# A change to a kernel

A Trainium2 kernel in raw Bass. Each change is traced through the code before it is run; then its result is given, and at the end why.

## The inputs

From the reference program:

~~~python
D_MODEL = 2048
BATCH = 1
SEQ = 256
DEPTH = 1
CHUNK = 64
N_BRANCH = 4
BRANCH_WIDTH = D_MODEL // 2
POOL_WIDTH = BRANCH_WIDTH
POOL_WINDOWS = (2, 4, 8, 16)
POOL_GROUP = POOL_WIDTH // len(POOL_WINDOWS)
SSD_INNER = BRANCH_WIDTH
SSD_HEADDIM = 64
SSD_HEADS = SSD_INNER // SSD_HEADDIM
SSD_STATE = 128
SSD_GROUPS = 4
SSD_HPG = SSD_HEADS // SSD_GROUPS
SSD_CONV = 4
SSD_CONV_DIM = SSD_INNER + 2 * SSD_GROUPS * SSD_STATE
SSD_NORM_GROUPS = SSD_GROUPS
HGRN_KDIM = 128
HGRN_HEADS = BRANCH_WIDTH // HGRN_KDIM
HGRN_VDIM = BRANCH_WIDTH // HGRN_HEADS
HGRN_KEY_WIDTH = HGRN_HEADS * HGRN_KDIM
HGRN_VAL_WIDTH = HGRN_HEADS * HGRN_VDIM
MEM_TOKENS = 256
MEM_HEADS = 4
MEM_WIDTH = BRANCH_WIDTH
MEM_HEAD_DIM = MEM_WIDTH // MEM_HEADS
IN_SPLITS = (POOL_WIDTH, SSD_INNER, SSD_CONV_DIM, SSD_HEADS,
             HGRN_KEY_WIDTH, HGRN_KEY_WIDTH, HGRN_VAL_WIDTH, HGRN_VAL_WIDTH,
             MEM_WIDTH, N_BRANCH * D_MODEL)
IN_COLS = sum(IN_SPLITS)
N_EXPERTS = 64
~~~

The reference program's inputs, by name, type and shape:

~~~text
x: float32 [1, 256, 2048]
mem: float32 [1, 256, 2048]
w_in: float32 [1, 2048, 17424]
conv_w: float32 [1, 4, 2048]
conv_b: float32 [1, 2048]
dt_bias: float32 [1, 16]
a_log: float32 [1, 16]
d_skip: float32 [1, 16]
ssd_norm: float32 [1, 1024]
pool_w: float32 [1, 4, 256, 256]
pool_scale: float32 [1, 1024]
hgrn_lb: float32 [1, 1024]
hgrn_norm: float32 [1, 128]
w_mem_kv: float32 [1, 2048, 2048]
w_branch: float32 [1, 4, 1024, 2048]
w_o: float32 [1, 2048, 2048]
ln1_g: float32 [1, 2048]
ln1_b: float32 [1, 2048]
w_router: float32 [1, 2048, 64]
router_bias: float32 [1, 64]
w_exp_gate: float32 [1, 64, 2048, 256]
w_exp_up: float32 [1, 64, 2048, 256]
w_exp_down: float32 [1, 64, 256, 2048]
w_sh_gate: float32 [1, 2048, 256]
w_sh_up: float32 [1, 2048, 256]
w_sh_down: float32 [1, 256, 2048]
ln2_g: float32 [1, 2048]
ln2_b: float32 [1, 2048]
~~~

## The kernel

This version passes the check below. Parts that the changes do not touch are left out, as marked.

~~~python
import concourse.bass as bass
from concourse import mybir
from concourse.alu_op_type import AluOpType as ALU
f32 = mybir.dt.float32
f32r = mybir.dt.float32r
i32 = mybir.dt.int32
u8 = mybir.dt.uint8
ACT = mybir.ActivationFunctionType
AX = mybir.AxisListType
P = 128
D = 2048
S = 256
TT = S // P
KT = D // P
PARTS = 4
UK, UC = 8, 256
HALVES = 9
QMEM, POOL, FGT, QRY, XS, BC, OGATE, VAL, ZG = range(HALVES)
UP = 2 * HALVES
DBLK = D // UC
UM = 12
WC = 512
WK = 4
WBLK = D // WC
UW = 24
OUT_ORDER = ((0, 0), (0, 1), (0, 2), (1, 0), (1, 1), (1, 2), (0, 3), (1, 3),
             (2, 0), (2, 1), (2, 2), (2, 3), (3, 0), (3, 1), (3, 2), (3, 3))
N_X = 4
N_KV = 16
N_P0 = N_X + N_KV
N_M0 = N_P0 + PARTS * UP
N_O0 = N_M0 + DBLK * UM
N_S0 = N_O0 + 2 * DBLK
N_D0 = N_S0 + 4
N_UNITS = N_D0 + 2
LAST = (("o", 0), ("o", 1), ("o", 2), ("o", 3), ("o", 4), ("o", 5), ("s", 0), ("o", 6), ("o", 7), ("s", 1), ("o", 8),
        ("o", 9), ("s", 2), ("o", 10), ("o", 11), ("s", 3), ("o", 12), ("o", 13), ("o", 14), ("o", 15), ("d", 0), ("d", 1))
AT = {w: N_O0 + i for i, w in enumerate(LAST)}
START = 1
RAW, SPLIT = 3, 2
E = 64
TOPK, GROUPS, TOPG = 8, 8, 4
PAIRS = E // 2
CAP = 64
ROUTED_SCALE = 2.5
MASK_SCORE = -1e4
FE = 256
ALPHA = 2.0 ** 0.25
EPS = 1e-5
LEVELS = 9
NP = 28
QUADS = PAIRS // 2
Q4 = 4 * CAP
def build_trunk(nc, units, params, hnorm, wdt, dtb, alog, poolm, poolw, xtok, lnp, wrt, rbias, wgu, wd, out):
    base = 16512
    def at(name, kb, shape, dt=f32):
        return nc.alloc_sbuf_tensor_at(name, shape, dt, offset=base + int(kb * 1024))
# ... lines 58 to 65 left out
    before = at("before", 89.5, [P, P])
# ... lines 67 to 81 left out
    def tmp(name, shape, dt=f32, start=144):
        n = 1
        for d in shape[1:]:
            n *= d
        t = at(name, start + tok[0], shape, dt)
        tok[0] += (n * 4 + 31) // 32 * 32 / 1024
        assert start + tok[0] <= 207.8, (name, tok[0])
        return t
    poolmix = tmp("poolmix", [P, TT, S])
    poolwt = tmp("poolwt", [P, 2, UC])
    upool = tmp("upool", [P, TT, UC])
    dpool = tmp("dpool", [P, 2, S])
    qm = tmp("qm", [P, 2, S])
    vm = tmp("vm", [P, 2, UC])
    prob = tmp("prob", [P, TT, S])
    probT = tmp("probT", [P, 2, S])
    fgate = tmp("fgate", [P, 2 * S])
    fr = tmp("fr", [P, 2, S])
    kk = tmp("kk", [P, 2, S])
    qq = tmp("qq", [P, 2, S])
    blk = [fgate, tmp("blk2", [P, S])] + [tmp(f"blk{2 ** j}", [P, S >> (j - 1)]) for j in range(2, 8)]
    att = tmp("att", [P, 2 * TT, P])
    attx = tmp("attx", [P, 2, P])
    vh = tmp("vh", [P, TT, UC])
    gs = tmp("gs", [P, 2, S])
    th = tmp("th", [P, 2, S])
    up = tmp("up", [P, 4, 3 + S])
    cv = tmp("cv", [P, 4, S])
    tc = tmp("tc", [P, 4, S])
    xt = tmp("xt", [P, TT, UC])
    dec = tmp("dec", [P, 3, 4, P])
    ta = tmp("ta", [P, 3, 4, P])
    cbm = tmp("cbm", [P, 3, P])
    osq, rh, rs = th[:, :, :].rearrange("p a b -> p (a b)"), kk[:, :, :].rearrange("p a b -> p (a b)"), blk[1]
    zs, yss = fr, qq
    wdt_raw = at("wdt_raw", 176, [P, KT * 16])
    wdt_st = at("wdt_split", 177, [P, KT, 2, 16], f32r)
    wdt_hi, wdt_lo = wdt_st[:, :, 0, :], wdt_st[:, :, 1, :]
    dtbias = at("dtbias", 179, [P, 32])
    aneg = at("aneg", 179.25, [P, 32])
    dts = at("dts", 179.5, [P, 8, 32])
    xi = at("xi", 181, [P, 2 * P], i32)
    xf = at("xf", 182, [P, 3, P])
    N_CONST = 14
    yhi = [at(f"yhi{n}", o, [P, UK, S], f32r) for n, o in enumerate((96, 144, 160, 176))]
    ylo = [at(f"ylo{n}", o + 8, [P, UK, S], f32r) for n, o in enumerate((96, 144, 160, 176))]
    ghi = at("merged_hi", 112, [P, KT, S], f32r)
    glo = at("merged_lo", 128, [P, KT, S], f32r)
    sig = at("sig", 192, [P, 2, TT, WC])
    macc = at("macc", 200, [P, TT, WC])
    mtmp = at("mtmp", 204, [P, WC])
    htok = at("h", 144, [P, TT, D])
    lng = [at("ln1_gain", 96, [P, D]), at("ln2_gain", 0, [P, D])]
    lnb = [at("ln1_bias", 104, [P, D]), at("ln2_bias", 8, [P, D])]
    bns = at("bns", 204, [P, TT, 4, 6])
    bna = at("bna", 204.25, [P, TT, 2])
    bnr = at("bnr", 204.5, [P, TT, 4])
    wrt_raw = at("wrt_raw", 192, [P, KT, E])
    hhi = at("hhi", 112, [P, KT, S], f32r)
    hlo = at("hlo", 128, [P, KT, S], f32r)
    hT = at("hT", 128, [P, KT, S])
    s_hi = [at(f"s_hi{j}", (0, 16, 160, 176)[j], [P, UK * UC], f32r) for j in range(4)]
    s_lo = [at(f"s_lo{j}", (8, 24, 168, 184)[j], [P, UK * UC], f32r) for j in range(4)]
    sth = at("sth", 112, [P, 2 * S])
    sact = at("sact", 114, [P, 2 * S])
    shi = at("shi", 116, [P, 2, S], f32r)
    slo = at("slo", 118, [P, 2, S], f32r)
    EE = [P, TT, E]
    score, choice, masked, repl, sel, wsel, rtmp = (at(f"router{j}", 90.5 + j * 0.5, EE) for j in range(7))
    gmax = at("gmax", 94, [P, TT, GROUPS, 8])
    gsum = at("gsum", 200, [P, TT, GROUPS])
    gcmp = at("gcmp", 200.25, [P, TT, GROUPS, GROUPS])
    gcmp2 = at("gcmp2", 200.75, [P, TT, GROUPS, GROUPS])
    gmask = at("gmask", 201.25, [P, TT, GROUPS])
    gpen = at("gpen", 201.5, [P, TT, GROUPS])
    top8 = at("top8", 201.75, [P, TT, 8])
    wsum = at("wsum", 202, [P, TT, 2])
    rbias_t = at("router_bias", 95.25, [P, E])
    glt = at("group_before", 95, [P, GROUPS, GROUPS])
    acc = [at("acc0", 32, [P, D]), at("acc1", 192, [P, D])]
    tok_hi = at("h_tok_hi", 96, [P, TT, D], f32r)
    tok_lo = at("h_tok_lo", 144, [P, TT, D], f32r)
    EP = E + 8
    rank = at("rank", 205.5, [P, TT, EP])
    wgt = at("wgt", 206.25, [P, TT, EP])
    slots = at("slots", 94.75, [P, CAP])
    rounds = at("rounds", 207.25, [P, 1], i32)
    rcnt = at("rcnt", 207.3125, [P, 4])
    wgu_t = [at(f"wgu{c}", (0, 16, 160, 176)[c], [P, 2, 4, 2 * FE]) for c in range(4)]
    wd_t = [at("wd0", 128, [P, 2, D]), at("wd1", 112, [P, 2, D])]
    xg = [at(f"xg{j}", 40 + 16 * j, [P, KT, Q4]) for j in range(2)]
    yehi = at("ye_hi", 72, [P, D], f32r)
    yelo = at("ye_lo", 80, [P, D], f32r)
    pick = at("pick", 200, [P, TT, 4, CAP], f32r)
    pickw = at("pickw", 202, [P, TT, 2, CAP])
    pickT = at("pickT", 203, [P, TT, P], f32r)
    eth = at("eth", 90.5, [P, FE])
    eact = at("eact", 91.5, [P, FE])
    eactT = at("eactT", 92.5, [P, 2, P])
    pickwT = at("pickwT", 93.5, [P, TT * P])
    wslot = at("wslot", 207.5, [P, 1])
    bank = [nc.alloc_psum_tensor(f"bank{b}", [P, 512], f32) for b in range(8)]
    def sem(name):
        return nc.alloc_semaphore(name)
    raw_full = [sem(f"raw_full{s}") for s in range(RAW)]
    hi_done, lo_done, unit_used = sem("hi_done"), sem("lo_done"), sem("unit_used")
    par_in, const_ok, dt_in = sem("par_in"), sem("const_ok"), sem("dt_in")
    mem_read = sem("mem_read")
    lb_e, lb_x = sem("lb_ready"), sem("lb_exp")
    NH = 8
    def cnt(i, per, k):
        return i * per + k
    FIRST = ((mhi, mlo, 0), 0, (mhi, mlo, 1), 1, (xhi, xlo, 0), (xhi, xlo, 1))
    def half_count(p, h):
        return p * UP + (N_KV + 2 * h)
    def dense(pe, n, u, out_bank, act_hi, act_lo, kofs, first, last, tokens_stationary):
        hi, lo = whi[u % SPLIT], wlo[u % SPLIT]
        pe.wait_ge(lo_done, n + 1)
        m = None
        for t in range(2):
            for k in range(UK):
                wh, wl = (w[:, k * UC:(k + 1) * UC] for w in (hi, lo))
                xh, xl = act_hi[:, kofs + k, :], act_lo[:, kofs + k, :]
                for j, (w, x) in enumerate(((wh, xh), (wh, xl), (wl, xh))):
                    if tokens_stationary:
                        lhsT, rhs = x[:, t * P:(t + 1) * P], w
                    else:
                        lhsT, rhs = w[:, t * P:(t + 1) * P], x
                    m = nc.tensor.matmul(out_bank[:, t * UC:(t + 1) * UC], lhsT, rhs,
                                         start=first and t == 0 and k == 0 and j == 0,
                                         stop=last and k == UK - 1 and j == 2, skip_group_check=True)
        m.then_inc(unit_used, 1)
        return m
    def dense_wide(pe, n, u, banks, act_hi, act_lo, kofs, first, last):
        hi, lo = whi[u % SPLIT], wlo[u % SPLIT]
        pe.wait_ge(lo_done, n + 1)
        m = None
        for t in range(TT):
            for k in range(WK):
                wh, wl = (w[:, k * WC:(k + 1) * WC] for w in (hi, lo))
                xh, xl = (x[:, kofs + k, t * P:(t + 1) * P] for x in (act_hi, act_lo))
                for j, (x, w) in enumerate(((xh, wh), (xh, wl), (xl, wh))):
                    m = nc.tensor.matmul(banks[t][:, :], x, w, start=first and k == 0 and j == 0,
                                         stop=last and k == WK - 1 and j == 2)
        m.then_inc(unit_used, 1)
        return m
    names = ("u_ok pmix_in pw_in dp_ps dp_ok yp_ps yp_ok qm_ok vm_ok sc_ps nmx_ok p_ok pn_ok pt_ps pt_ok cx_ps cx_ok "
             "f_exp kk_ok qt_ok lev_ps lev_ok lev_k x_ps x_ok vh_ok gt_ok gs_ok o_ps osq_ok oss_ps ovar_ok osd_ok yh_ok "
             "up_ok cv_ok tc_ok xc_ok xtp_ps xt_ok cb_ps cb_ok ta_ok dec_ps dec_ok g_ok y_ps tz_ok y1_ok ysq_ok "
             "yss_ps yvar_ok ysd_ok ys_ok vch").split()
    s = {n: sem("part_" + n) for n in names}
    dt_ps, dt_e, dt_l, dt_a, dt_w = sem("dt_ps"), sem("dt_e"), sem("dt_l"), sem("dt_a"), sem("dt_w")
    upz = sem("up_zeroed")
    dt_chain = sem("dt_chain")
    mg = {n: sem("merge_" + n) for n in "y0_hi y0_lo y1_hi y1_lo y2_hi y2_lo y3_hi y3_lo gate_ok mul_ok block_ok ch sum_ok tr_ps hi_ok".split()}
    og = {n: sem("out_" + n) for n in
         "x_in res_ok ln_in stats_ok sd_ok nrm_ok scaled_ok tr_ps ht_ok hi_ok lo_ok ln_ch w_in".split()}
    rt = {n: sem("router_" + n) for n in "ps exp_ok sel_ok rk_ps ch rounds_ok ready".split()}
    tk = {n: sem("tokens_" + n) for n in "alpha_ok hi_ok lo_ok".split()}
    sh = {n: sem("shared_" + n) for n in "th_ok a_ok hi_ok lo_ok acc_ok ch dps".split()}
    ex = {n: sem("expert_" + n) for n in
         "gu_free wslot_ok y_split pick_ok pickw_ok ga_ps xg_act xg_dve gu_ps th_ok a_ok ch at_ps at_ok pt_ps pt_ok y_ps y_ok "
         "sc_ps acc_ok zero round_end out_ok g2 d_free".split()}
    gu_full = [sem(f"expert_gu_full{c}") for c in range(4)]
    d_full = [sem(f"expert_d_full{c}") for c in range(2)]
    VC = 35
    def unit_wait(i, per, b, u):
        assert per % RAW == 0
        return (i * (per // RAW) + (b + u) // RAW + 1) * 16
    blkctx = nc.Block()
    block = blkctx.__enter__()
    @block.sync
    def _(sp):
        for u in range(RAW):
            sp.dma_start(raw[u][:, :], units[u]).then_inc(raw_full[u], 16)
        sp.dma_start(wdt_raw[:, :], wdt).then_inc(dt_in, 16)
        sp.dma_start(par[:, :, :], params).then_inc(par_in, 16)
        sp.dma_start(hnw[:, 0:1], hnorm).then_inc(par_in, 16)
        sp.dma_start(dtbias[:, :], dtb).then_inc(par_in, 16)
        sp.dma_start(aneg[:, :], alog).then_inc(par_in, 16)
        with sp.Fori(1, N_UNITS // RAW) as r:
            for u in range(RAW):
                sp.wait_ge(hi_done, r * RAW + (u + 1 - RAW))
                sp.wait_ge(lo_done, r * RAW + (u + 1 - RAW))
                sp.dma_start(raw[u][:, :], units[r * RAW + u]).then_inc(raw_full[u], 16)
        def load_down(pair, it):
            for c in range(2):
                if it is not None:
                    sp.wait_ge(ex["d_free"] if c == 0 else ex["y_ps"], (it if c == 0 else it * 4) + START)
                elif c == 1:
                    sp.wait_ge(sh["dps"], 8)
                sp.dma_start(wd_t[c][:, :, :], wd[pair, c]).then_inc(d_full[c], 16)
        def load_pair(it, pair):
            for c in range(4):
                sp.wait_ge(ex["gu_free"], it * 4 + (c - 3) + START)
                sp.dma_start(wgu_t[c][:, :, :, :], wgu[pair, c]).then_inc(gu_full[c], 16)
            load_down(pair, it)
        for c in range(4):
            sp.wait_ge(unit_used, N_S0 + c + 1 - N_X)
            sp.dma_start(wgu_t[c][:, :, :, :], wgu[0, c]).then_inc(gu_full[c], 16)
        load_down(0, None)
        sp.wait_ge(rt["rounds_ok"], 1)
        with sp.Fori(1, PAIRS) as pair:
            load_pair(pair, pair)
        n_rounds = sp.value_load(rounds[0:1, 0:1], min_val=1, max_val=4)
        with sp.If(n_rounds > 1):
            with sp.Fori(1, n_rounds) as b:
                with sp.Fori(0, PAIRS) as pair:
                    load_pair(b * PAIRS + pair, pair)
        sp.wait_ge(ex["gu_free"], n_rounds * (4 * PAIRS) + START)
        sp.dma_start(lng[1][:, :], lnp[2].partition_broadcast(P)).then_inc(ex["g2"], 16)
        sp.dma_start(lnb[1][:, :], lnp[3].partition_broadcast(P)).then_inc(ex["g2"], 16)
        for t in range(TT):
            for c in range(2):
                sp.wait_ge(og["scaled_ok"], 4 * TT + t * 4 + c * 2 + 2)
                sl = slice(c * 1024, (c + 1) * 1024)
                sp.dma_start(out[t * P:(t + 1) * P, sl], acc[t][:, sl]).then_inc(ex["out_ok"], 16)
        sp.wait_ge(ex["out_ok"], 32 * TT)
    started = [s[n] for n in "cv_ok cx_ps dec_ps dp_ps gs_ok kk_ok o_ps oss_ps p_ok pt_ps sc_ps vh_ok x_ok x_ps y1_ok "
                             "y_ps yh_ok yp_ps ys_ok yss_ps".split()]
    started += [mg[n] for n in "block_ok gate_ok mul_ok".split()] + [og["res_ok"]]
    started += [ex[n] for n in "a_ok acc_ok at_ps d_free ga_ps gu_free pt_ok pt_ps xg_act xg_dve y_ok y_ps y_split".split()]
    @block.gpsimd
    def _(pool):
        for one in started:
            pool.sem_inc(one, START)
        chain = [0]
        def link(ins):
            chain[0] += 1
            ins.then_inc(const_ok, 1)
            pool.wait_ge(const_ok, chain[0])
        link(nc.gpsimd.memset(ones[:, :], 1.0))
        link(nc.gpsimd.memset(ident[:, :], 0.0))
        link(nc.gpsimd.memset(quart[:, :, :], 0.25))
        link(nc.gpsimd.affine_select(out=ident[:, :], in_=ident[:, :], compare_op=ALU.not_equal, fill=1.0, base=0,
                                     pattern=[[-1, P]], channel_multiplier=1))
        link(nc.gpsimd.affine_select(out=later[:, :], in_=ones[:, :], compare_op=ALU.is_gt, fill=0.0, base=0,
                                     pattern=[[-1, P]], channel_multiplier=1))
        link(nc.gpsimd.affine_select(out=upto[:, :], in_=ones[:, :], compare_op=ALU.is_ge, fill=0.0, base=0,
                                     pattern=[[1, P]], channel_multiplier=-1))
        link(nc.gpsimd.affine_select(out=before[:, :], in_=ones[:, :], compare_op=ALU.is_gt, fill=0.0, base=0,
                                     pattern=[[1, P]], channel_multiplier=-1))
        for b in (0, 2):
            link(nc.gpsimd.affine_select(out=quart[:, b, :], in_=quart[:, b, :], compare_op=ALU.is_ge, fill=0.0,
                                         base=0, pattern=[[1, P]], channel_multiplier=-1))
        link(nc.gpsimd.iota(xi[:, 0:P], [[1, P]], base=0, channel_multiplier=0))
        link(nc.gpsimd.iota(xi[:, P:2 * P], [[0, P]], base=0, channel_multiplier=1))
        link(nc.gpsimd.iota(slots[:, :], [[1, CAP]], base=0, channel_multiplier=0, allow_small_or_imprecise_dtypes=True))
        link(nc.gpsimd.memset(glt[:, :, :], 1.0))
        link(nc.gpsimd.affine_select(out=glt[:, :, :], in_=glt[:, :, :], compare_op=ALU.is_gt, fill=0.0, base=0,
                                     pattern=[[1, GROUPS], [-1, GROUPS]], channel_multiplier=0))
        assert chain[0] == N_CONST
        with pool.Fori(0, PARTS) as p:
            pool.wait_ge(s["cx_ps"], p + START)
            pool.wait_ge(mem_read, NH)
            pool.wait_ge(unit_used, 2 * NH)
            nc.gpsimd.tensor_copy(vm[:, :, :], vmem[:, bass.ds(p, 1), :, :].rearrange("p o t c -> p (o t) c"))\
                .then_inc(s["vm_ok"], 1)
        pool.dma_start(rbias_t[:, :], rbias.partition_broadcast(P)).then_inc(og["w_in"], 16)
        pool.wait_ge(unit_used, N_M0 + (WBLK - 1) * UW + 12 - N_X)
        for t in range(TT):
            pool.dma_start(htok[:, t, :], xtok[t * P:(t + 1) * P, :]).then_inc(og["x_in"], 16)
        pool.wait_ge(mg["block_ok"], 2 * WBLK + START)
        pool.wait_ge(unit_used, N_O0 - N_X)
        pool.dma_start(wrt_raw[:, :, :], wrt).then_inc(og["w_in"], 16)
        pool.dma_start(lng[0][:, :], lnp[0].partition_broadcast(P)).then_inc(og["ln_in"], 16)
        pool.dma_start(lnb[0][:, :], lnp[1].partition_broadcast(P)).then_inc(og["ln_in"], 16)
    @block.tensor
    def _(pe):
        def dt_mm():
            pe.wait_ge(dt_w, 2)
            pe.wait_ge(lo_done, len(FIRST))
            for t in range(TT):
                for k in range(KT):
                    sl = slice(t * P, (t + 1) * P)
                    nc.tensor.matmul(bank[7][:, 32 * t:32 * t + 32], xhi[:, k, sl],
                                     wdt_st[:, k, :, :].rearrange("p a h -> p (a h)"), start=k == 0, stop=False,
                                     skip_group_check=True)
                    m = nc.tensor.matmul(bank[7][:, 32 * t:32 * t + 16], xlo[:, k, sl], wdt_hi[:, k, :], start=False,
                                         stop=k == KT - 1, skip_group_check=True)
            m.then_inc(dt_ps, 1)
        for h in range(NH):
            if h >= 3:
                pe.wait_ge(mem_read, h - 2)
            for j in range(2):
                n = N_X + 2 * h + j
                dense(pe, n if h else 2 * j + 1, n, bank[h % 3], mhi, mlo, UK * j, j == 0, j == 1, h >= 4)
            if h == 2:
# ... lines 370 to 403 left out
            def mm(o, a, b, start=True, stop=True, **kw):
                return nc.tensor.matmul(o, a, b, start=start, stop=stop, **kw)
# ... lines 406 to 550 left out
        def merge_turn(b):
            pe.wait_ge(mg["sum_ok"], b + 1)
            for i in range(2):
                for k in range(2):
                    for t in range(TT):
                        m = nc.tensor.transpose(bank[6 + i][:, k * S + t * P:k * S + (t + 1) * P],
                                                macc[:, t, (2 * i + k) * P:(2 * i + k + 1) * P], ident[:, :])
                m.then_inc(mg["tr_ps"], 1)
# ... lines 559 to 574 left out
        def turn(k2):
            b = bank[3 + k2 % 4]
            pe.wait_ge(og["scaled_ok"], (k2 // 2 + 1) * TT)
            if k2 >= 4:
                pe.wait_ge(og["hi_ok"], k2 - 3)
            for j in range(2):
                for t in range(TT):
                    k = 2 * k2 + j
                    mi = nc.tensor.transpose(b[:, j * S + t * P:j * S + (t + 1) * P], htok[:, t, k * P:(k + 1) * P], ident[:, :])
            mi.then_inc(og["tr_ps"], 1)
        def logits(c):
            pe.wait_ge(og["w_in"], 32)
            pe.wait_ge(og["ht_ok"], 2 * c + 2)
            for k in range(4 * c, 4 * c + 4):
                for t in range(TT):
                    mi = nc.tensor.matmul(bank[(7, 2)[t]][:, 0:E], hT[:, k, t * P:(t + 1) * P], wrt_raw[:, k, :],
                                          start=k == 0, stop=k == KT - 1)
            mi.then_inc(rt["ps"], 1)
        def shared(u, t, ks):
            j, out_bank = u // 2, bank[u % 2]
            pe.wait_ge(og["lo_ok"], 4 * j + 4)
            pe.wait_ge(lo_done, AT["s", u] + 1)
            for k in ks:
                wh, wl = (w[:, k * UC + t * P:k * UC + (t + 1) * P] for w in (s_hi[u], s_lo[u]))
                xh, xl = hhi[:, UK * j + k, :], hlo[:, UK * j + k, :]
                for i, (w, x) in enumerate(((wh, xh), (wh, xl), (wl, xh))):
                    mi = nc.tensor.matmul(out_bank[:, t * UC:(t + 1) * UC], w, x, start=j == 0 and t == 0 and k == 0 and i == 0,
                                          stop=j == 1 and k == UK - 1 and i == 2, skip_group_check=True)
            if t == TT - 1 and ks[-1] == UK - 1:
                mi.then_inc(unit_used, 1)
        every = range(UK)
        for k2 in range(4):
            turn(k2)
        logits(0)
        turn(4)
        turn(5)
        logits(1)
        logits(2)
        pe.wait_ge(og["res_ok"], 8 + START)
        shared(0, 0, every)
        turn(6)
        turn(7)
        shared(0, 1, every[:4])
        logits(3)
        shared(0, 1, every[4:])
        for u in range(1, 3):
            for t in range(TT):
                shared(u, t, every)
        shared(3, 0, every)
        pe.wait_ge(rt["sel_ok"], 1)
        nc.tensor.matmul(bank[7][:, 0:E], before[:, :], sel[:, 0, :], start=True, stop=True)
        nc.tensor.matmul(bank[7][:, E:2 * E], before[:, :], sel[:, 1, :], start=True, stop=False)
        nc.tensor.matmul(bank[7][:, E:2 * E], ones[:, :], sel[:, 0, :], start=False, stop=True)
        nc.tensor.matmul(bank[7][:, 2 * E:3 * E], ones[:, :], sel[:, 0, :], start=True, stop=False)
        nc.tensor.matmul(bank[7][:, 2 * E:3 * E], ones[:, :], sel[:, 1, :], start=False, stop=True).then_inc(rt["rk_ps"], 1)
        shared(3, 1, every)
        pe.wait_ge(sh["lo_ok"], 1)
        for j in range(2):
            n = N_D0 + j
            pe.wait_ge(lo_done, AT["d", j] + 1)
            for t in range(TT):
                for c in range(2):
                    i = 4 * j + 2 * t + c
                    b = bank[2 + i % 5]
                    if i >= 5:
                        pe.wait_ge(sh["acc_ok"], i - 4)
                    for f in range(2):
                        sl = slice(f * 1024 + c * 512, f * 1024 + (c + 1) * 512)
                        for jj, (a, w) in enumerate(((shi, whi), (slo, whi), (shi, wlo))):
                            mi = nc.tensor.matmul(b[:, :], a[:, f, t * P:(t + 1) * P], w[n % SPLIT][:, sl],
                                                  start=f == 0 and jj == 0, stop=f == 1 and jj == 2)
                    mi.then_inc(sh["dps"], 1)
        pe.wait_ge(sh["dps"], 8)
        pe.sem_inc(unit_used, 2)
        pe.wait_ge(rt["rounds_ok"], 1)
        pe.wait_ge(sh["acc_ok"], 8)
        n_rounds = pe.value_load(rounds[0:1, 0:1], min_val=1, max_val=4)
        with pe.Fori(0, n_rounds) as b:
            pe.wait_ge(tk["lo_ok"], TT)
            def gather_block(i, j, before):
                pe.wait_ge(ex[("xg_act", "xg_dve")[j % 2]], b * (2 * PAIRS + 4) + before + START)
                for k in range(2):
                    o = bank[j % 2][:, k * Q4:(k + 1) * Q4]
                    sl = slice((2 * i + k) * P, (2 * i + k + 1) * P)
                    for t in range(TT):
                        for x, h in enumerate((tok_hi, tok_lo)):
                            mi = nc.tensor.matmul(o, h[:, t, sl], pick[:, t, :, :].rearrange("p j s -> p (j s)"),
                                                  start=t == 0 and x == 0, stop=t == TT - 1 and x == 1)
                mi.then_inc(ex["ga_ps"], 1)
            def scatter(i, chunks):
                for j in chunks:
                    t, c = j // 4, j % 4
                    pe.wait_ge(ex["acc_ok"], b * (8 * PAIRS + 8) + i * 8 + max(0, j - 1) + START)
                    for x, y in enumerate((yehi, yelo)):
                        mi = nc.tensor.matmul(bank[6 + c % 2][:, :], pickT[:, t, :], y[:, c * 512:(c + 1) * 512],
                                              start=x == 0, stop=x == 1)
                    mi.then_inc(ex["sc_ps"], 1)
            pe.wait_ge(ex["pick_ok"], b * (QUADS + 2) + 1)
            for j in range(8):
                gather_block(j, j, j // 2)
            with pe.Fori(0, PAIRS // 4) as four:
                for u in range(4):
                    pair = four * 4 + u
                    it = b * PAIRS + pair
                    buf, half = xg[u // 2], u % 2
                    if half == 0:
                        pe.wait_ge(ex["xg_act"], b * (2 * PAIRS + 4) + (pair * 2 + 4) + START)
                        pe.wait_ge(ex["xg_dve"], b * (2 * PAIRS + 4) + (pair * 2 + 4) + START)
                    pe.wait_ge(ex["a_ok"], it + START)
                    for c in range(4):
                        pe.wait_ge(gu_full[c], it * 16 + 16)
                        for k in range(4):
                            for j in range(2):
                                mi = nc.tensor.matmul(bank[3][CAP * j:CAP * j + CAP, :],
                                                      buf[:, 4 * c + k, CAP * (2 * half + j):CAP * (2 * half + j + 1)],
                                                      wgu_t[c][:, j, k, :], start=c == 0 and k == 0, stop=c == 3 and k == 3)
                        mi.then_inc(ex["gu_free"], 1)
                    pe.wait_ge(ex["zero"], b * 3 + 3)
                    pe.wait_ge(ex["y_split"], it * 4 + START)
                    pe.wait_ge(ex["pt_ok"], it + START)
                    if half == 0:
                        pe.wait_ge(ex["pick_ok"], b * (QUADS + 2) + (four * 2 + (u // 2 + 2)))
                    for j in range(3):
                        gather_block(4 * half + j, j, pair * 2 + (4 + j // 2))
                        scatter(pair, (2 * j, 2 * j + 1))
                    pe.wait_ge(ex["a_ok"], it + 1 + START)
                    for f in range(2):
                        mi = nc.tensor.transpose(bank[2][:, f * P:(f + 1) * P], eact[:, f * P:(f + 1) * P], ident[:, :])
                    mi.then_inc(ex["at_ps"], 1)
                    gather_block(4 * half + 3, 3, pair * 2 + 5)
                    scatter(pair, (6, 7))
                    pe.wait_ge(ex["at_ok"], it + 1)
                    pe.wait_ge(ex["pickw_ok"], b * (PAIRS + 1) + (pair + 1))
                    for t in range(TT):
                        mi = nc.tensor.transpose(bank[2][:, S + t * P:S + (t + 1) * P],
                                                 pickw[:, t, :, :].rearrange("p j s -> p (j s)"), ident[:, :])
                    mi.then_inc(ex["pt_ps"], 1)
                    for f in range(2):
                        pe.wait_ge(d_full[f], it * 16 + 16)
                        for c in range(4):
                            if f == 0 and c == 2:
                                pe.wait_ge(ex["xg_act"], b * (2 * PAIRS + 4) + (pair * 2 + 6) + START)
                            if f == 0 and c == 3:
                                pe.wait_ge(ex["xg_dve"], b * (2 * PAIRS + 4) + (pair * 2 + 6) + START)
                            for j in range(2):
                                mi = nc.tensor.matmul(bank[(4, 5, 0, 1)[c]][CAP * j:CAP * j + CAP, :],
                                                      eactT[:, f, CAP * j:CAP * j + CAP],
                                                      wd_t[f][:, j, c * 512:(c + 1) * 512], start=f == 0, stop=f == 1)
                            if f == 0 and c == 3:
                                mi.then_inc(ex["d_free"], 1)
                            if f == 1:
                                mi.then_inc(ex["y_ps"], 1)
            pe.wait_ge(ex["y_split"], b * (4 * PAIRS) + 4 * PAIRS + START)
            pe.wait_ge(ex["pt_ok"], b * PAIRS + PAIRS + START)
            scatter(PAIRS, range(8))
    @block.scalar
    def _(act):
        for n, what in enumerate(FIRST):
            act.wait_ge(raw_full[n % RAW], (n // RAW + 1) * 16)
            if what in (0, 1):
                nc.scalar.activation(whi[what][:, :], raw[n % RAW][:, :], ACT.Copy).then_inc(hi_done, 1)
            else:
                h, _, j = what
                nc.scalar.activation(h[:, UK * j:UK * j + UK, :].rearrange("p k t -> p (k t)"), raw[n % RAW][:, :],
                                     ACT.Copy).then_inc(hi_done, 1)
        act.wait_ge(dt_in, 16)
        nc.scalar.activation(wdt_hi, wdt_raw[:, :].rearrange("p (k h) -> p k h", h=16), ACT.Copy).then_inc(dt_w, 1)
        def hi(n, u, count):
            act.wait_ge(raw_full[u % RAW], count)
            act.wait_ge(unit_used, n - N_X - SPLIT + 1)
            nc.scalar.activation(whi[u % SPLIT][:, :], raw[u % RAW][:, :], ACT.Copy).then_inc(hi_done, 1)
        for h in range(NH):
            for j in range(2):
                n = N_X + 2 * h + 2 + j
                hi(n, n, (n // RAW + 1) * 16)
            act.wait_ge(unit_used, 2 * h + 2)
            if h < 4:
                o = kT[:, 2 * h:2 * h + 2, :]
            else:
                o = vmem[:, h - 4, :, :]
            nc.scalar.activation(o, bank[h % 3][:, :].rearrange("p (t c) -> p t c", t=2), ACT.Copy).then_inc(mem_read, 1)
            if h == 0:
                act.wait_ge(par_in, 64)
                nc.scalar.activation(dts[:, 7, :], aneg[:, :], ACT.Exp).then_inc(dt_a, 1)
            if h == 1:
                act.wait_ge(lb_e, 1)
                nc.scalar.activation(small[:, 1, :], small[:, 0, :], ACT.Exp).then_inc(lb_x, 1)
            if h == 3:
                act.wait_ge(dt_e, 1)
                nc.scalar.activation(dts[:, 2, :], dts[:, 1, :], ACT.Exp).then_inc(dt_l, 1)
# ... lines 765 to 770 left out
            def b3(b):
                return bank[b][:, :].rearrange("p (t c) -> p t c", t=2)
# ... lines 773 to 861 left out
        def branch_high(n):
            if n == 1:
                act.wait_ge(s["ys_ok"], 2 * PARTS + START)
                act.wait_ge(s["yss_ps"], PARTS + START)
            if n == 2:
                act.wait_ge(s["yh_ok"], PARTS + START)
            if n == 3:
                act.wait_ge(s["cx_ok"], PARTS)
            nc.scalar.activation(yhi[n][:, :, :], yT[:, n, :, :], ACT.Copy).then_inc(mg[f"y{n}_hi"], 1)
        def merge_act(b, first):
            for u in range(4, UW + 5):
                if u > 4:
                    hi(b * UW + (N_M0 + u), N_M0 + u, unit_wait(b, UW, N_M0, u))
                if u in (5, 11, 17, 23):
                    n = u // 6
                    act.wait_ge(unit_used, b * UW + (N_M0 + 6 * n + 4 - N_X))
                    act.wait_ge(mg["mul_ok"], b * 8 + (0, 0, 2, 4)[n] + START)
                    for t in range(TT):
# ... lines 880 to 890 left out
        with act.Fori(1, WBLK) as b:
            merge_act(b, False)
        act.wait_ge(unit_used, N_O0 - N_X)
        def hi_last(what, j):
            n = AT[what, j]
            act.wait_ge(raw_full[n % RAW], (n // RAW + 1) * 16)
            if what == "o":
                act.wait_ge(unit_used, N_O0 + j - N_X - SPLIT + 1)
                dst = whi[(N_O0 + j) % SPLIT]
            elif what == "s":
                dst = s_hi[j]
            else:
                act.wait_ge(unit_used, N_S0 - 1 + j - N_X)
                dst = whi[(N_D0 + j) % SPLIT]
            nc.scalar.activation(dst[:, :], raw[n % RAW][:, :], ACT.Copy).then_inc(hi_done, 1)
        for what, j in LAST[5:-2]:
            hi_last(what, j)
        def norm_part(k):
            act.wait_ge(og["stats_ok"], k + 1)
            nc.scalar.activation(bnr[:, :, 1:2], bnr[:, :, 0:1], ACT.Sqrt).then_inc(og["sd_ok"], 1)
# ... lines 911 to 926 left out
        nc.scalar.activation(acc[1][:, :], htok[:, 1, :], ACT.Copy, scale=ALPHA).then_inc(tk["alpha_ok"], 1)
        act.wait_ge(unit_used, N_S0 + 3 - N_X)
        nc.scalar.activation(sth[:, :], bank[0][:, :], ACT.Tanh, scale=0.5).then_inc(sh["th_ok"], 1)
        act.wait_ge(lo_done, AT["s", 3] + 1)
# ... lines 931 to 935 left out
        with act.Fori(0, n_rounds) as b:
            def gathered(buf, i, before):
                act.wait_ge(ex["ga_ps"], b * (4 * PAIRS + 8) + before + 1 + START)
                nc.scalar.activation(xg[buf][:, 2 * i:2 * i + 2, :], bank[0][:, :].rearrange("p (k s) -> p k s", k=2),
                                     ACT.Copy).then_inc(ex["xg_act"], 1)
            for j in range(0, 8, 2):
                gathered(0, j, j)
            with act.Fori(0, PAIRS // 4) as four:
                for u in range(4):
                    pair = four * 4 + u
                    it = b * PAIRS + pair
                    buf, half = 1 - u // 2, u % 2
                    act.wait_ge(ex["gu_free"], it * 4 + 4 + START)
                    nc.scalar.activation(eth[:, :], bank[3][:, 0:FE], ACT.Tanh, scale=0.5).then_inc(ex["th_ok"], 1)
                    for j in (0, 2):
                        gathered(buf, 4 * half + j, pair * 4 + (8 + j))
                    act.wait_ge(ex["at_ps"], it + 1 + START)
                    act.wait_ge(ex["y_ps"], it * 4 + START)
                    nc.scalar.activation(eactT[:, :, :], bank[2][:, 0:S].rearrange("p (f s) -> p f s", f=2), ACT.Copy)\
                        .then_inc(ex["at_ok"], 1)
                    act.wait_ge(ex["pt_ps"], it + 1 + START)
                    act.wait_ge(ex["y_split"], it * 4 + START)
                    nc.scalar.activation(pickwT[:, :], bank[2][:, S:2 * S], ACT.Copy, accum_out=wslot[:, :])\
                        .then_inc(ex["wslot_ok"], 1)
                    act.wait_ge(ex["wslot_ok"], it + 1)
                    act.wait_ge(ex["sc_ps"], b * (8 * PAIRS + 8) + (pair * 8 + 8))
                    for c in range(4):
                        act.wait_ge(ex["y_ps"], it * 4 + (c + 1) + START)
                        nc.scalar.activation(yehi[:, c * 512:(c + 1) * 512], bank[(4, 5, 0, 1)[c]][:, :], ACT.Copy,
                                             scale=wslot[:, :]).then_inc(ex["y_ok"], 1)
        norm_part(1)
    @block.vector
    def _(dve):
        V = nc.vector
        def lo(u, n, dst=None, src_hi=None):
            dve.wait_ge(hi_done, n + 1)
            V.tensor_tensor(wlo[u % SPLIT][:, :], raw[u % RAW][:, :], whi[u % SPLIT][:, :].bitcast(f32),
                            ALU.subtract).then_inc(lo_done, 1)
# ... lines 974 to 984 left out
        def link(ins):
            chain[0] += 1
            ins.then_inc(dt_chain, 1)
            dve.wait_ge(dt_chain, chain[0])
        def level_masks(ks):
            for k in ks:
                a, b = xf[:, 1 + k % 2, :], xf[:, 1 + (k + 1) % 2, :]
                link(V.tensor_scalar(b, xf[:, 0, :], float(2 ** (k + 1)), None, ALU.is_ge))
                link(V.tensor_tensor(lmask[:, k, :], a, b, ALU.subtract))
        v, ab, e1, u1, ln1, w1, m1, aa = (dts[:, j, :] for j in range(8))
        lbs, t0, t1 = par[:, :, 24:26], small[:, 0, :].rearrange("p (a b) -> p a b", b=2), \
            small[:, 1, :].rearrange("p (a b) -> p a b", b=2)
        for n in range(N_X + 2, N_P0 + 2):
            lo(n, n)
            if n == 6:
# ... lines 1000 to 1057 left out
            def step(ins):
                c[0] += 1
                ins.then_inc(s["vch"], 1)
                dve.wait_ge(s["vch"], cnt(p, VC, c[0]))
            def b3(b):
                return bank[b][:, :].rearrange("p (t c) -> p t c", t=2)
            def par_of(j):
                return prm[:, j:j + 1]
            def conv(i):
                step(V.tensor_scalar(cv[:, i, :], up[:, i, 3:3 + S], par_of(4 * i + 3), par_of(16 + i), ALU.mult, ALU.add))
                for j in range(2, -1, -1):
                    ins = V.scalar_tensor_tensor(cv[:, i, :], up[:, i, j:j + S], par_of(4 * i + j), cv[:, i, :],
                                                 ALU.mult, ALU.add)
                    if j > 0 or i % 2 == 0:
                        step(ins)
                    else:
                        ins.then_inc(s["cv_ok"], 1)
                        dve.wait_ge(s["cv_ok"], cnt(p, 2, 1 + i // 2) + START)
            def lev_step(ins, k):
                ins.then_inc(s["lev_ok"], 1)
                dve.wait_ge(s["lev_ok"], cnt(p, 17, k))
# ... lines 1079 to 1103 left out
            def flat(t):
                return t[:, :, :].rearrange("p a b -> p (a b)")
# ... lines 1106 to 1215 left out
        def merge_dve(b, first):
            c = [0]
            def mstep(ins):
                c[0] += 1
                ins.then_inc(mg["ch"], 1)
                dve.wait_ge(mg["ch"], b * 5 + c[0])
            for u in range(4, UW + 5):
# ... lines 1223 to 1229 left out
                if u in (7, 13, 19, 25):
                    n = u // 6 - 1
                    dve.wait_ge(unit_used, b * UW + (N_M0 + 6 * n + 6 - N_X))
                    for t in range(TT):
                        dve.wait_ge(mg["gate_ok"], b * 8 + (2 * n + t + 1) + START)
# ... lines 1235 to 1256 left out
        def residual(c, units):
            dve.wait_ge(unit_used, N_O0 + units - N_X)
            for t in range(TT):
                hs = htok[:, t, c * WC:(c + 1) * WC]
                V.scalar_tensor_tensor(hs, hs, ALPHA, bank[(0, 2, 4, 0)[c] + t][:, :], ALU.mult, ALU.add)\
                    .then_inc(og["res_ok"], 1)
        def lo_last(what, j):
            n = AT[what, j]
            h, l = {"o": (whi[(N_O0 + j) % SPLIT], wlo[(N_O0 + j) % SPLIT]), "s": (s_hi[j % 4], s_lo[j % 4]),
                    "d": (whi[(N_D0 + j) % SPLIT], wlo[(N_D0 + j) % SPLIT])}[what]
            dve.wait_ge(hi_done, n + 1)
            V.tensor_tensor(l[:, :], raw[n % RAW][:, :], h[:, :].bitcast(f32), ALU.subtract).then_inc(lo_done, 1)
        lch = [0]
        def lstep(ins):
            lch[0] += 1
            ins.then_inc(rt["ch"], 1)
            dve.wait_ge(rt["ch"], lch[0])
        def chunk_stats(src, c):
            for t in range(TT):
                lstep(V.bn_stats(bns[:, t, c, :], src[t][:, c * 512:(c + 1) * 512]))
        def norm_stats(k):
            for t in range(TT):
                lstep(V.bn_aggr(bna[:, t, :], bns[:, t, :, :]))
            V.tensor_scalar(bnr[:, :, 0:1], bna[:, :, 1:2], EPS, None, ALU.add).then_inc(og["stats_ok"], 1)
            dve.wait_ge(og["sd_ok"], k + 1)
            lstep(V.reciprocal(bnr[:, :, 2:3], bnr[:, :, 1:2]))
        def norm_scale(k, t, sl):
            v = (htok[:, t, :], acc[t])[k][:, sl]
            lstep(V.scalar_tensor_tensor(v, v, bna[:, t, 0:1], lng[k][:, sl], ALU.subtract, ALU.mult))
            V.scalar_tensor_tensor(v, v, bnr[:, t, 2:3], lnb[k][:, sl], ALU.mult, ALU.add).then_inc(og["scaled_ok"], 1)
# ... lines 1287 to 1300 left out
        def h_low(c):
            dve.wait_ge(rt["ps"], c + 1)
            for k2 in (2 * c, 2 * c + 1):
                dve.wait_ge(og["hi_ok"], k2 + 1)
                sl = slice(2 * k2, 2 * k2 + 2)
                V.tensor_tensor(hlo[:, sl, :], hT[:, sl, :], hhi[:, sl, :].bitcast(f32), ALU.subtract).then_inc(og["lo_ok"], 1)
# ... lines 1307 to 1344 left out
        def acc_start(chunks):
            for i in chunks:
                j, t, cc = i // 4, i // 2 % 2, i % 2
                dve.wait_ge(sh["dps"], i + 1)
                sl = slice(j * 1024 + cc * 512, j * 1024 + (cc + 1) * 512)
                dve.wait_ge(tk["alpha_ok"], TT)
                V.tensor_tensor(acc[t][:, sl], acc[t][:, sl], bank[2 + i % 5][:, :], ALU.add).then_inc(sh["acc_ok"], 1)
# ... lines 1352 to 1363 left out
        lstep(V.tensor_scalar(rank[:, :, 0:E], rtmp[:, :, :], 1000.0, None, ALU.subtract))
        dve.wait_ge(unit_used, N_D0 - N_X)
        V.scalar_tensor_tensor(sact[:, :], sact[:, :], 0.5, bank[1][:, :], ALU.mult, ALU.mult).then_inc(sh["a_ok"], 1)
        lstep(V.tensor_reduce(rcnt[:, 0:1], bank[7][:, 2 * E:3 * E], AX.X, ALU.max))
# ... lines 1368 to 1380 left out
        dve.wait_ge(rt["rounds_ok"], 1)
        dve.wait_ge(unit_used, N_UNITS - N_X)
        n_rounds = dve.value_load(rounds[0:1, 0:1], min_val=1, max_val=4)
        with dve.Fori(0, n_rounds) as b:
            def choose(g):
                r = rank[:, :, bass.ds(g * 4, 4)].unsqueeze(3).broadcast_to([P, TT, 4, CAP])
                sl = slots[:, :].unsqueeze(1).unsqueeze(1).broadcast_to([P, TT, 4, CAP])
                V.tensor_tensor(pick[:, :, :, :], sl, r, ALU.is_equal).then_inc(ex["pick_ok"], 1)
            def weigh(g):
                r = rank[:, :, bass.ds(g * 2, 2)].unsqueeze(3).broadcast_to([P, TT, 2, CAP])
                w = wgt[:, :, bass.ds(g * 2, 2)].unsqueeze(3).broadcast_to([P, TT, 2, CAP])
                sl = slots[:, :].unsqueeze(1).unsqueeze(1).broadcast_to([P, TT, 2, CAP])
                V.tensor_tensor(pickw[:, :, :, :], sl, r, ALU.is_equal).then_inc(ex["round_end"], 1)
                dve.wait_ge(ex["round_end"], b * (PAIRS + 2) + (g + 1))
                V.tensor_tensor(pickw[:, :, :, :], pickw[:, :, :, :], w, ALU.mult).then_inc(ex["pickw_ok"], 1)
            def gathered(buf, i, before):
                dve.wait_ge(ex["ga_ps"], b * (4 * PAIRS + 8) + before + 1 + START)
                V.tensor_copy(xg[buf][:, 2 * i:2 * i + 2, :], bank[1][:, :].rearrange("p (k s) -> p k s", k=2))\
                    .then_inc(ex["xg_dve"], 1)
            def add_out(i, chunks):
                for j in chunks:
                    t, c = j // 4, j % 4
                    dve.wait_ge(ex["sc_ps"], b * (8 * PAIRS + 8) + (i * 8 + j + 1))
                    a = acc[t][:, c * 512:(c + 1) * 512]
                    V.tensor_tensor(a, a, bank[6 + c % 2][:, :], ALU.add).then_inc(ex["acc_ok"], 1)
# ... lines 1406 to 1415 left out
            with dve.Fori(0, PAIRS // 4) as four:
                for u in range(4):
                    pair = four * 4 + u
                    it = b * PAIRS + pair
                    buf, half = 1 - u // 2, u % 2
                    dve.wait_ge(ex["th_ok"], it + 1)
                    dve.wait_ge(ex["at_ps"], it + START)
                    V.scalar_tensor_tensor(eact[:, :], eth[:, :], 1.0, bank[3][:, 0:FE], ALU.add, ALU.mult)\
                        .then_inc(ex["ch"], 1)
                    dve.wait_ge(ex["ch"], it + 1)
                    V.scalar_tensor_tensor(eact[:, :], eact[:, :], 0.5, bank[3][:, FE:2 * FE], ALU.mult, ALU.mult)\
                        .then_inc(ex["a_ok"], 1)
                    dve.wait_ge(ex["acc_ok"], b * (8 * PAIRS + 8) + pair * 8 + START)
# ... lines 1429 to 1432 left out
                    add_out(pair, (6, 7))
                    dve.wait_ge(ex["wslot_ok"], it + 1)
                    V.tensor_scalar(pickT[:, :, :], bank[2][:, S:2 * S].rearrange("p (t s) -> p t s", t=TT), 0.0, None,
                                    ALU.is_gt).then_inc(ex["pt_ok"], 1)
                    for c in range(4):
                        dve.wait_ge(ex["y_ok"], it * 4 + (c + 1) + START)
                        sl = slice(c * 512, (c + 1) * 512)
                        V.scalar_tensor_tensor(yelo[:, sl], bank[(4, 5, 0, 1)[c]][:, :], wslot[:, :],
# ... lines 1441 to 1458 left out
    blkctx.__exit__(None, None, None)
def _unit(w):
    return w.reshape(UK, P, UC).transpose(1, 0, 2).reshape(P, UK * UC)
def _wide(w):
    return w.reshape(WK, P, WC).transpose(1, 0, 2).reshape(P, WK * WC)
def _wide_columns(w):
    return [_wide(w[k:k + WK * P]) for k in range(0, w.shape[0], WK * P)]
def _columns(w):
    return [_unit(w[k:k + UK * P]) for k in range(0, w.shape[0], UK * P)]
def kernel(**inputs):
    import numpy as np
    import concourse.bacc as bacc
    from concourse.bass_utils import run_bass_kernel_spmd
    v = {k: np.asarray(a) for k, a in inputs.items()}
    w_in, w_branch = v["w_in"][0], v["w_branch"][0]
    W = PARTS * UC
    o_pool, o_z, o_xbc = 0, W, 2 * W
    o_dt = 4 * W
    o_q, o_f, o_i, o_g, o_mem, o_gate = (o_dt + 16 + W * j for j in range(6))
    tokens = _columns(v["x"][0].T) + _columns(v["mem"][0].T)
    units = []
    for c in range(2 * PARTS):
        kv = _columns(v["w_mem_kv"][0][:, c * UC:(c + 1) * UC])
        units += kv if c else [tokens[2], kv[0], tokens[3], kv[1], tokens[0], tokens[1]]
    for p in range(PARTS):
        for o in (o_mem, o_pool, o_f, o_q, o_xbc):
            units += _columns(w_in[:, o + p * UC:o + (p + 1) * UC])
        o_b, o_c = o_xbc + W + p * P, o_xbc + W + W // 2 + p * P
        units += _columns(np.concatenate([w_in[:, o_b:o_b + P], w_in[:, o_c:o_c + P]], axis=1))
        for o in (o_g, o_i, o_z):
            units += _columns(w_in[:, o + p * UC:o + (p + 1) * UC])
    for b in range(WBLK):
        sl = slice(b * WC, (b + 1) * WC)
        for n in range(4):
            units += _wide_columns(w_in[:, o_gate + n * D:o_gate + (n + 1) * D][:, sl])
            units += _wide_columns(w_branch[n][:, sl])
    gate, up = _columns(v["w_sh_gate"][0]), _columns(v["w_sh_up"][0])
    for what, j in LAST[:-2]:
        if what == "o":
            c, kc = OUT_ORDER[j]
            units.append(_wide(v["w_o"][0][kc * WK * P:(kc + 1) * WK * P, c * WC:(c + 1) * WC]))
        else:
            units.append((gate, up)[j % 2][j // 2])
    for c in range(2):
        w = v["w_sh_down"][0][:, c * 1024:(c + 1) * 1024]
        units.append(w.reshape(2, P, 1024).transpose(1, 0, 2).reshape(P, UK * UC))
    params = np.zeros((P, PARTS, NP), np.float32)
    for p in range(PARTS):
        for t, c in enumerate((p * UC, p * UC + P, W + p * P, W + W // 2 + p * P)):
            params[:, p, 4 * t:4 * t + 4] = v["conv_w"][0][:, c:c + P].T
            params[:, p, 16 + t] = v["conv_b"][0][c:c + P]
        for j in range(2):
            c = p * UC + j * P
            params[:, p, 20 + j] = v["pool_scale"][0][c:c + P]
            params[:, p, 22 + j] = v["ssd_norm"][0][c:c + P]
            params[:, p, 24 + j] = v["hgrn_lb"][0][c:c + P]
            params[:, p, 26 + j] = np.repeat(v["d_skip"][0][4 * p + 2 * j:4 * p + 2 * j + 2], 64)
    pool = np.zeros((PARTS, S, S), np.float32)
    for g in range(PARTS):
        for t in range(S):
            first = max(t + 1 - 2 ** (g + 1), 0)
            pool[g, first:t + 1, t] = 1.0 / (t + 1 - first)
            pool[g, t, t] -= 1.0
    def tiles(w):
        return w.reshape(-1, P, w.shape[-1]).transpose(1, 0, 2)
    gate_up = np.concatenate([v["w_exp_gate"][0], v["w_exp_up"][0]], axis=2)
    arrays = {
        "units": np.stack(units),
        "params": params,
        "hnorm": v["hgrn_norm"][0][:, None],
        "wdt": tiles(w_in[:, o_dt:o_dt + 16]).reshape(P, KT * 16),
        "dtb": np.broadcast_to(np.tile(v["dt_bias"][0], TT), (P, TT * 16)),
        "alog": np.broadcast_to(np.tile(v["a_log"][0], TT), (P, TT * 16)),
        "poolm": pool.reshape(PARTS, TT, P, S).transpose(0, 2, 1, 3),
        "poolw": v["pool_w"][0].reshape(PARTS, 2, P, UC).transpose(0, 2, 1, 3),
        "xtok": v["x"][0],
        "lnp": np.stack([v["ln1_g"][0], v["ln1_b"][0], v["ln2_g"][0], v["ln2_b"][0]]),
        "wrt": tiles(v["w_router"][0]),
        "rbias": v["router_bias"][0],
        "wgu": gate_up.reshape(PAIRS, 2, 4, 4, P, 2 * FE).transpose(0, 2, 4, 1, 3, 5),
        "wd": v["w_exp_down"][0].reshape(PAIRS, 2, 2, P, D).transpose(0, 2, 3, 1, 4),
    }
    arrays = {k: np.ascontiguousarray(a) for k, a in arrays.items()}
    nc = bacc.Bacc("TRN2", target_bir_lowering=False, num_devices=1)
    handles = [nc.dram_tensor(k, a.shape, mybir.dt.from_np(a.dtype), kind="ExternalInput").ap() for k, a in arrays.items()]
    out = nc.dram_tensor("out", (S, D), f32, kind="ExternalOutput").ap()
    build_trunk(nc, *handles, out)
    r = run_bass_kernel_spmd(nc, [arrays], core_ids=[0])
    return r.results[0]["out"].reshape(1, S, D)
~~~

## The check

Each version is built for the chip and then run in the instruction-level simulator with its race detector on. The run must end, and the outputs must be finite and agree with the reference within bounds. A version can fail by a data race, a semaphore race, a deadlock, NaN or inf, wrong values, a read of memory that it has not written, or a refusal by the build. The simulator fills memory that was never written with NaN and refuses most reads of bytes that still belong to an earlier tile. The race detector takes semaphore waits and drains, with what follows from them, as order. Queue order serves between TensorE's matmuls and transposes, except in the row-tile case below; on another engine it does not order a compute instruction's write after an earlier compute instruction's read, whatever the distance. It also counts as data races, when nothing orders them, two engines on one PSUM bank and 32-partition quadrant, reads included; two matmuls from different row tiles of one tiling mode into one bank and quadrant; and two Pool instructions in which different Q7 cores both read or both write the same 16 partitions, the cores being counted from each operand's start partition. A wait on an engine's compute instruction covers its earlier compute instructions. Most reads of SBUF or PSUM bytes last written under another tensor's name are refused, padding included.

## Change 1, to the kernel above

~~~diff
--- before.py
+++ after.py
@@ -168,6 +168,7 @@
     rounds = at("rounds", 207.25, [P, 1], i32)
     rcnt = at("rcnt", 207.3125, [P, 4])
     wgu_t = [at(f"wgu{c}", (0, 16, 160, 176)[c], [P, 2, 4, 2 * FE]) for c in range(4)]
+    wgu_row = [at(f"wgu_row{h}", 160 * h, [P, 2 * 2 * 4 * 2 * FE]) for h in range(2)]
     wd_t = [at("wd0", 128, [P, 2, D]), at("wd1", 112, [P, 2, D])]
     xg = [at(f"xg{j}", 40 + 16 * j, [P, KT, Q4]) for j in range(2)]
     yehi = at("ye_hi", 72, [P, D], f32r)
@@ -242,7 +243,7 @@
     ex = {n: sem("expert_" + n) for n in
          "gu_free wslot_ok y_split pick_ok pickw_ok ga_ps xg_act xg_dve gu_ps th_ok a_ok ch at_ps at_ok pt_ps pt_ok y_ps y_ok "
          "sc_ps acc_ok zero round_end out_ok g2 d_free".split()}
-    gu_full = [sem(f"expert_gu_full{c}") for c in range(4)]
+    gu_full = [sem(f"expert_gu_full{h}") for h in range(2)]
     d_full = [sem(f"expert_d_full{c}") for c in range(2)]
     VC = 35
     def unit_wait(i, per, b, u):
@@ -272,13 +273,13 @@
                     sp.wait_ge(sh["dps"], 8)
                 sp.dma_start(wd_t[c][:, :, :], wd[pair, c]).then_inc(d_full[c], 16)
         def load_pair(it, pair):
-            for c in range(4):
-                sp.wait_ge(ex["gu_free"], it * 4 + (c - 3) + START)
-                sp.dma_start(wgu_t[c][:, :, :, :], wgu[pair, c]).then_inc(gu_full[c], 16)
+            for h in range(2):
+                sp.wait_ge(ex["gu_free"], it * 4 + (2 * h - 2) + START)
+                sp.dma_start(wgu_row[h][:, :], wgu[pair, h]).then_inc(gu_full[h], 16)
             load_down(pair, it)
-        for c in range(4):
-            sp.wait_ge(unit_used, N_S0 + c + 1 - N_X)
-            sp.dma_start(wgu_t[c][:, :, :, :], wgu[0, c]).then_inc(gu_full[c], 16)
+        for h in range(2):
+            sp.wait_ge(unit_used, N_S0 + 2 * h + 2 - N_X)
+            sp.dma_start(wgu_row[h][:, :], wgu[0, h]).then_inc(gu_full[h], 16)
         load_down(0, None)
         sp.wait_ge(rt["rounds_ok"], 1)
         with sp.Fori(1, PAIRS) as pair:
@@ -682,7 +683,8 @@
                         pe.wait_ge(ex["xg_dve"], b * (2 * PAIRS + 4) + (pair * 2 + 4) + START)
                     pe.wait_ge(ex["a_ok"], it + START)
                     for c in range(4):
-                        pe.wait_ge(gu_full[c], it * 16 + 16)
+                        if c % 2 == 0:
+                            pe.wait_ge(gu_full[c // 2], it * 16 + 16)
                         for k in range(4):
                             for j in range(2):
                                 mi = nc.tensor.matmul(bank[3][CAP * j:CAP * j + CAP, :],
@@ -1535,7 +1537,7 @@
         "lnp": np.stack([v["ln1_g"][0], v["ln1_b"][0], v["ln2_g"][0], v["ln2_b"][0]]),
         "wrt": tiles(v["w_router"][0]),
         "rbias": v["router_bias"][0],
-        "wgu": gate_up.reshape(PAIRS, 2, 4, 4, P, 2 * FE).transpose(0, 2, 4, 1, 3, 5),
+        "wgu": gate_up.reshape(PAIRS, 2, 2, 2, 4, P, 2 * FE).transpose(0, 2, 5, 3, 1, 4, 6).reshape(PAIRS, 2, P, 32 * FE),
         "wd": v["w_exp_down"][0].reshape(PAIRS, 2, 2, P, D).transpose(0, 2, 3, 1, 4),
     }
     arrays = {k: np.ascontiguousarray(a) for k, a in arrays.items()}
~~~

### Trace

1. The diff, hunk by hunk.
- Hunk 1 adds `wgu_row[h]`, SBUF tensors at 0 KiB and 160 KiB, shape `[P, 2*2*4*2*FE]` = [128, 8192] fp32. `wgu_t` stays.
- Hunk 2 cuts `gu_full` from four semaphores to two.
- Hunk 3 changes `load_pair` and the first load: two DMAs into `wgu_row[h]` in place of four into `wgu_t[c]`, with new counts on `gu_free` and `unit_used`.
- Hunk 4 makes TensorE wait on `gu_full[c // 2]` only for even `c`. The matmul line below it is unchanged.
- Hunk 5 changes the host layout of `wgu` to `(PAIRS, 2, P, 32*FE)`.

2. Space and aliasing. One row is 8192 × 4 B = 32 KiB per partition. `wgu_row[0]` spans 0 to 32 KiB and `wgu_row[1]` spans 160 to 192 KiB. Each `wgu_t[c]` is 2·4·512·4 B = 16 KiB at 0, 16, 160, 176. So `wgu_row[0]` lies exactly over `wgu_t[0]` and `wgu_t[1]`, and `wgu_row[1]` over `wgu_t[2]` and `wgu_t[3]`. The neighbours `acc0` (32) and `acc1` (192) start where the rows end. No new bytes are taken. Overlapping `at` tensors already exist, for example `s_hi` over `wgu_t`; whether the builder treats this one differently is not shown, and the verdict does not rest on it.

3. Host layout. `gate_up` is (64, 2048, 512). The old reshape is (pair, j, c, k, P, 512), transposed to (pair, c, P, j, k, 512). The new reshape is (pair, j, h, c', k, P, 512), with row index ((h·2 + c')·4 + k)·128 + p, so c = 2h + c'. The transpose `(0, 2, 5, 3, 1, 4, 6)` gives (pair, h, P, c', j, k, 512). The last four dims make 2·2·4·512 = 8192 = `32 * FE`. Inside a partition, c' = 0 fills elements 0 to 4095 in the order (j, k, col), which is the layout of `wgu_t[2h]`, and c' = 1 fills the place of `wgu_t[2h+1]`. Physically the bytes equal those of the passing version.

4. DMA legality. `wgu[pair, h]` is [128, 8192] fp32, the destination is [128, 8192] fp32, issued from SP, no cast, each partition one contiguous run of 32 KiB, 4 MiB in all. The Trainium skill, "DMA: Bandwidth & Descriptors", sets the limit at 65,535 descriptors per engine, and its warning about awkward rows concerns rows longer than 64 KiB. With 128 partitions over 16 engines there are 8 rows per engine, far below the limit.

5. First load against the shared expert's operands. Does the wider DMA overwrite `s_hi`/`s_lo` while TensorE still reads them? `s_hi[j]`, `s_lo[j]` sit at (0, 8), (16, 24), (160, 168), (176, 184). The old wait for `c` was `N_S0 + c + 1 - N_X`, met when `shared(c, ...)` increments `unit_used` on its last matmul. The new wait is `N_S0 + 2h + 2 - N_X`. For h = 0 that is the old value for c = 1, so `shared(0)` and `shared(1)` are done, covering 0 to 32 KiB. For h = 1 it is the old value for c = 3, `N_D0 - N_X`, covering 160 to 192 KiB. The increments come from matmuls, and a wait on an engine's compute instruction covers its earlier compute instructions. Each new wait is the stricter of the two it replaces.

6. Can that later first load deadlock? `shared(1)` and `shared(3)` wait on `og["lo_ok"]` and `lo_done`, fed by unit DMAs that SP issues before this point. `load_down(0, None)` still follows a wait for `N_S0 + 4 - N_X`, as before. No cycle arises.

7. Steady loads, `gu_free`. It starts at `START` = 1 and gains one per `c`, so after chunk c of trip `it` it reads 4·it + c + 2.
- it = 1, h = 0: wait 4 − 2 + 1 = 3, reached after chunk 1 of trip 0. Both chunks under row 0 have been read.
- it = 1, h = 1: wait 4 + 0 + 1 = 5, reached after chunk 3 of trip 0.
- it = 16: waits 63 and 65; chunk 1 of trip 15 gives 60 + 3 = 63, chunk 3 gives 65.
- it = 31: waits 123 and 125; trip 30 gives 120 + 3 and 120 + 5.
The write after read is ordered on every trip, and the same formula holds for later rounds through `b * PAIRS + pair`.

8. `gu_full` counts. Each trip adds 16 to each of the two semaphores. TensorE waits `it*16 + 16`: 16 at trip 0, 272 at trip 16, 512 at trip 31. Could two DMAs in flight fill one count? The next DMA on `gu_full[h]` is issued only after `gu_free` shows chunk 2h+1 of the previous trip, which TensorE runs after its wait on that semaphore passed. One DMA is in flight per semaphore. The removed waits for c = 1 and c = 3 are covered: those bytes arrive with the DMA waited for at c = 0 and c = 2, earlier in TensorE's stream. Trip `it` needs loads that depend only on trip `it − 1`, so nothing blocks for ever.

9. Second layer norm. `lng[1]`, `lnb[1]` at 0 and 8 KiB are loaded after `gu_free` reaches `n_rounds*128 + START`, that is after the last chunk's matmuls, which follow the last row DMA. That wait is untouched and still suffices.

10. Names: who writes `wgu_t`? The reader is `wgu_t[c][:, j, k, :]` in the gate/up matmul into `bank[3]`. Before the change the writer was `sp.dma_start(wgu_t[c][:, :, :, :], ...)`. Both such lines are replaced by `sp.dma_start(wgu_row[h][:, :], ...)`. No printed line writes a tensor named `wgu0` to `wgu3` any more, and the diff leaves the matmul operand as it was. At trip 0, c = 0, k = 0, j = 0, after `pe.wait_ge(gu_full[0], 16)`, the matmul reads elements 0 to 511 at offset 0 under the name `wgu0`; those bytes were last written under the name `wgu_row0`. The check refuses most reads of bytes last written under another tensor's name.

11. Do other aliases in the code contradict this? At 128 KiB, `hT` and `hlo` share bytes: `h_low` reads `hT[:, sl, :]` and writes `hlo[:, sl, :]`, and `shared` then reads `hlo`. At 0 KiB `hi_last` writes `s_hi[j]` and `shared` reads `s_hi[u]`. In these printed cases the reader uses the last writer's name. The writer of `hT` lies in lines left out. The new pair `wgu_row`/`wgu_t` is the one printed case with different names, and no line rewrites the bytes between the DMA and the matmul.

12. Weighing. Layout, waits and counts hold (steps 3, 5 to 9), so the values would be right and no race, semaphore race or deadlock is found. The one fault is step 10: it occurs on every schedule, at the first expert matmul, since `n_rounds` is at least 1. A refusal by the build is only possible and nothing printed points to it. The forecast is a refused read of `wgu0`, whose bytes belong to `wgu_row0`.

Verdict before the run: it reads memory that it has not written, or goes out of bounds (chance of passing: 5 in 100).

### Result

The version read memory that it had not written, or went out of bounds.

~~~text
RuntimeError: Attempt to read data for sbuf tensor wgu0_177 (id: 134) accessed memory that's potentially conflicting with
  - wgu_row0_181 (line 57, 
~~~

## Trying a fix

Step 10 found this fault: `wgu0_177` is the matmul operand, `wgu_row0_181` the DMA's tensor; the message is cut after "line 57,". The repair must read under the name that the DMA writes. The operand is changed, since restoring `wgu_t` as destination would undo the wide load.

~~~diff
--- before.py
+++ after.py
@@ -690,5 +690,6 @@
                                 mi = nc.tensor.matmul(bank[3][CAP * j:CAP * j + CAP, :],
                                                       buf[:, 4 * c + k, CAP * (2 * half + j):CAP * (2 * half + j + 1)],
-                                                      wgu_t[c][:, j, k, :], start=c == 0 and k == 0, stop=c == 3 and k == 3)
+                                                      wgu_row[c // 2][:, ((c % 2) * 8 + j * 4 + k) * 2 * FE:((c % 2) * 8 + j * 4 + k + 1) * 2 * FE],
+                                                      start=c == 0 and k == 0, stop=c == 3 and k == 3)
                         mi.then_inc(ex["gu_free"], 1)
                     pe.wait_ge(ex["zero"], b * 3 + 3)
~~~

Writer and reader now share one name. The slice starts at (c % 2)·4096 + j·2048 + k·512 and is 512 wide, matching the host order (c', j, k, column); its largest end is 8192, the row's length. No byte, count or wait moves. The new risk is a wrong offset, and behind the refusal a left-out use of `wgu_t` or a miscounted wait could show. The counts on `gu_free` and `gu_full` check out, so this weighs little. Chance of passing: 93 in 100.

The patched version passed the check.

The run confirms that reading through `wgu_row` ends the refusal. The outputs agree with the reference, which bears out the slice and the layout, and the check found no race or deadlock in the counts. Address for address the matmul reads what it read before, so the patch quiets the name check and adds no order. It gives up nothing of the change, and the allocation of `wgu_t` stays with no printed use.

## Why change 1 failed

The deciding rule is the check's own: most reads of bytes last written under another tensor's name are refused, as this matmul's read of `wgu0` was. Before the change the same matmul was safe because `sp.dma_start(wgu_t[c][:, :, :, :], ...)` wrote under the name it reads.

Only the checker objects. The layout puts the right bytes at those addresses, and the Trainium skill, "DMA: Bandwidth & Descriptors", states that the full count of 16 means the data has landed. No chip run is shown.

The trace in hindsight. Step 10 decided it. The result settles the doubt of steps 2 and 12: the build accepted the overlapping allocation. The patched version keeps the host layout, the wide DMAs and the waits of steps 3 to 5 and 7 to 9, so those hold in the simulator. Step 6 was incomplete: `h_low` raises `og["lo_ok"]` only after the router products, which also wait for Pool's loads through `og["w_in"]`, so SP's unit DMAs alone do not feed it; it also rested partly on left-out lines that order these increments. Its conclusion held, since the patched version keeps the same waits and its run ended. Step 11 rested on the left-out writer of `hT`, as it said.

To carry over. When a write is moved to a new tensor allocated over old ones, as with these merged loads, check that every reader of those bytes, until they are written again, uses the tensor that was written, or a view of it.
